# A change to a kernel

A Trainium2 kernel in raw Bass. Each change is traced through the code before it is run; then its result is given, and at the end why.

## The inputs

From the reference program:

~~~python
D_MODEL = 1024
BATCH = 1
SEQ = 128
DEPTH = 2
DEC_BATCH = 1
DEC_SEQ = 512
PAST_LEN = 128
GRID_W = 64
ATTN_WIDTH = 512
N_HEADS = 8
N_KV_HEADS = 2
HEAD_DIM = 64
GQA = N_HEADS // N_KV_HEADS
ROPE_THETA = 10000.0
ROT_PAIRS = HEAD_DIM // 4
Q_BLOCK = 128
SSM_WIDTH = 512
SSM_HEADS = 8
SSM_HEAD_DIM = 64
SSM_GROUPS = 2
SSM_STATE = 64
CONV_W = 5
CHUNK = 128
N_EXPERTS = 16
EC_FACTOR = 2
EXPERT_FF = 1024
EPS = 1e-6
MIX_WIDTH = ATTN_WIDTH + SSM_WIDTH
Q_DIM = N_HEADS * HEAD_DIM
KV_DIM = N_KV_HEADS * HEAD_DIM
BC_DIM = SSM_GROUPS * SSM_STATE
CONV_DIM = SSM_WIDTH + 2 * BC_DIM
IN_DIM = Q_DIM + 2 * KV_DIM + CONV_DIM + SSM_WIDTH + 2 * SSM_HEADS
SPLITS = (Q_DIM, Q_DIM + KV_DIM, Q_DIM + 2 * KV_DIM, Q_DIM + 2 * KV_DIM + CONV_DIM,
          Q_DIM + 2 * KV_DIM + CONV_DIM + SSM_WIDTH)
kernel_name = "hybrid_attn_ssd_ec_diffusion_step"
~~~

The reference program's inputs, by name, type and shape:

~~~text
x_prompt: float32 [1, 128, 1024]
x_sample: float32 [1, 512, 1024]
cache_k: float32 [1, 2, 128, 2, 64]
cache_v: float32 [1, 2, 128, 2, 64]
state_ssm: float32 [1, 2, 2, 8, 64, 64]
c: float32 [1, 1024]
c_ctx: float32 [1024]
norm1: float32 [2, 1024]
norm2: float32 [2, 1024]
ada_w: float32 [2, 1024, 6144]
ada_b: float32 [2, 6144]
w_in: float32 [2, 1024, 2064]
conv_w: float32 [2, 5, 768]
conv_b: float32 [2, 768]
q_norm: float32 [2, 64]
k_norm: float32 [2, 64]
A_log: float32 [2, 2, 8]
dt_bias: float32 [2, 2, 8]
d_skip: float32 [2, 8]
ssm_norm: float32 [2, 512]
w_out: float32 [2, 1024, 1024]
w_router: float32 [2, 1024, 16]
w_gate: float32 [2, 16, 1024, 1024]
w_up: float32 [2, 16, 1024, 1024]
w_down: float32 [2, 16, 1024, 1024]
~~~

## The kernel

This version passes the check below. Parts that the changes do not touch are left out, as marked.

~~~python
from contextlib import ExitStack
import numpy as np
import concourse.bass as bass
from concourse import mybir
F32 = mybir.dt.float32
F32R = mybir.dt.float32r
I32 = mybir.dt.int32
U32 = mybir.dt.uint32
ALU = mybir.AluOpType
ACT = mybir.ActivationFunctionType
AX = mybir.AxisListType
P = 128
D = 1024
KD = D // P
LAYERS = 2
CTX, LAT = 128, 512
TOK = CTX + LAT
NT = TOK // P
HD = 64
HEADS, KVH = 8, 2
GQ = HEADS // KVH
XBC = 768
NC_ = XBC // P
CONV_W = 5
IN_DIM = 2064
C_Q, C_KV, C_XBC, C_Z, C_DT = 0, 512, 768, 1536, 2048
EXP = 16
CAP_L, CAP_C = 64, 16
SLOT = CAP_L + CAP_C
FF = 1024
EPS = 1e-6
GRID_W = 64
R_ADAB, R_N1, R_N2, R_SN, R_CB, R_CW, R_C, VROWS = 0, 48, 56, 64, 68, 74, 104, 120
B_QN, B_KN, B_AL, B_DTB, B_SK, BCOLS = 0, 64, 128, 144, 160, 168
SETS = ((0, 0, CTX), (1, CTX, LAT))
CW = 132
CL = CW + LAT
XL = CL + 4
def conv_cols(t):
    a = 0 if t == 0 else CW + (t - 1) * P
    return slice(a, a + P)
def build(nc, x_prompt, x_sample, cache_k, cache_v, state, vrows, bparams, rope, ada_w, w_in, w_out,
          w_router, w_gate, w_up, w_down, x_res, new_k, new_v, new_h):
    ctx = ExitStack()
    with ctx:
        def sb(name, shape, dt=F32):
            return ctx.enter_context(nc.sbuf_tensor(name, shape, dt))
        xn_dram = nc.dram_tensor("normed_rows", (TOK, D), F32, kind="Internal").ap()
        arena = sb("arena", [P, KD * IN_DIM + KD * D])
        RA = sb("RA", [P, NT * D])
        ident = sb("ident", [P, P])
# ... lines 52 to 59 left out
        mod = sb("mod", [P, 48, 2])
        amp1 = sb("amp1", [P, KD, 2])
        amp2 = sb("amp2", [P, KD, 2])
        silc = sb("silc", [P, KD, 2])
        dtr = sb("dtr", [P, NT, 16])
        dt_ = sb("dt_", [P, NT, 16])
# ... lines 66 to 76 left out
        hst = sb("hst", [P, 2, 2, P])
        wr = sb("wr", [P, KD, EXP])
        ss = sb("ss", [P, 3, NT])
        rs = sb("rs", [P, 3, NT])
# ... lines 81 to 86 left out
        am = sb("am", [P, NT])
        top = sb("top", [P, 2, SLOT])
        topu = sb("topu", [EXP, SLOT], U32)
        col = sb("col", [SLOT, 2, EXP + 1])
        idx_g = sb("idx_g", [SLOT, 1], I32)
        idx_s = sb("idx_s", [SLOT, 1], I32)
        gcur = sb("gcur", [SLOT, 1])
        hold = sb("hold", [P, 1])
        pgate = sb("pgate", [P, 2])
        trunk = ExitStack()
        def tb(name, shape):
            return trunk.enter_context(nc.sbuf_tensor(name, shape, F32))
        RB = tb("RB", [P, KD * TOK])
        RC = tb("RC", [P, NT * D])
        RD = tb("RD", [P, NT * 256])
        RE = tb("RE", [P, NC_ * XL])
        RF = tb("RF", [P, NC_ * CL])
        trunk.close()
        wh = sb("wh", [P, 8, 1024], F32R)
        wl = sb("wl", [P, 8, 1024], F32R)
        xeh = sb("xeh", [P, KD, SLOT], F32R)
        xel = sb("xel", [P, KD, SLOT], F32R)
        hdh = sb("hdh", [P, KD, SLOT], F32R)
        hdl = sb("hdl", [P, KD, SLOT], F32R)
        PS = ctx.enter_context(nc.psum_tensor("PS", [P, 8 * 512], F32))
        def bank(b, n=512):
            return PS[:, b * 512:b * 512 + n]
        x_t = RA[:, :].rearrange("p (t d) -> p t d", t=NT)
        cat = x_t
        hT = RB[:, :].rearrange("p (j s) -> p j s", j=KD)
        q_t = RC[:, 0:NT * 512].rearrange("p (t c) -> p t c", t=NT)
        z_t = RC[:, NT * 512:].rearrange("p (t c) -> p t c", t=NT)
        xr = RC[:, :].rearrange("p (t d) -> p t d", t=NT)
        kv_t = RD[:, :].rearrange("p (t c) -> p t c", t=NT)
        xin = RE[:, :].rearrange("p (c s) -> p c s", c=NC_)
# ... lines 122 to 133 left out
        EW = RB[:, 0:2048].rearrange("p (r c) -> p r c", r=2)
# ... lines 135 to 138 left out
        xw = [RB[:, 0:1024], RB[:, 1024:2048], RB[:, 2560:3584], RB[:, 3584:4608]]
        xg = RA[0:SLOT, 0:D]
        ys = RA[0:SLOT, D:2 * D]
        hid = RA[0:SLOT, 2 * D:3 * D]
        g2r = RA[0:SLOT, 3 * D:4 * D]
        wa = RE[0:EXP, 0:TOK]
        wb = RE[0:EXP, TOK:2 * TOK]
        primes = []
        class Signal:
            def __init__(self, name, per, unit=1, primed=False):
                self.sem = ctx.enter_context(nc.semaphore(name))
                self.per, self.unit = per, unit
                self.one = int(primed)
                if primed:
                    primes.append(self.sem)
            def at(self, l, n):
                return l * (self.per * self.unit) + (n * self.unit + self.one)
        class Chain:
            def __init__(self, eng, name, per):
                self.eng, self.name, self.per, self.n = eng, name, per, 0
                self.sem = ctx.enter_context(nc.semaphore(name))
            def start(self, rnd):
                self.rnd, self.n = rnd, 0
            def link(self, ins):
                self.n += 1
                ins.then_inc(self.sem, 1)
                self.eng.wait_ge(self.sem, self.rnd * self.per + self.n)
            def end(self):
                assert self.n == self.per, f"{self.name}: {self.n} links, {self.per} stated"
        dve_consts = ctx.enter_context(nc.semaphore("dve_consts"))
        pool_consts = ctx.enter_context(nc.semaphore("pool_consts"))
        rope_in = ctx.enter_context(nc.semaphore("rope_in"))
        x_copied = ctx.enter_context(nc.semaphore("x_copied"))
# ... lines 172 to 179 left out
        wout_in = Signal("wout_in", 1, 16)
        ew_in = [Signal(f"ew_in{i}", EXP, 16) for i in range(6)]
        vec_ps = Signal("vec_ps", 1)
        vp_rdy = Signal("vp_rdy", 1)
# ... lines 184 to 236 left out
        UN = NT * HEADS
# ... lines 238 to 251 left out
        kv_out = Signal("kv_out", 2, 16)
        h_out = Signal("h_out", 8, 16, primed=True)
        lg_ps = Signal("lg_ps", 1)
        lg_sub = Signal("lg_sub", 1)
        lg_e = Signal("lg_e", 1)
        aff_rdy = Signal("aff_rdy", 1)
        affT_ps = Signal("affT_ps", 1)
        top_rdy = Signal("top_rdy", 1)
        col_ps = Signal("col_ps", 1)
        col_rdy = Signal("col_rdy", 1)
        idx_rdy = Signal("idx_rdy", EXP + 1)
        idxs_rdy = Signal("idxs_rdy", EXP)
        held = Signal("held", 2 * EXP + 1, primed=True)
        gathered = Signal("gathered", EXP + 1, 16)
        scattered = Signal("scattered", EXP, 16)
        landed = Signal("landed", EXP, primed=True)
        xT_ps = Signal("xT_ps", EXP)
        xm_rdy = Signal("xm_rdy", EXP)
        xh_rdy = Signal("xh_rdy", EXP)
        xl_rdy = Signal("xl_rdy", EXP)
        hi_rdy = Signal("hi_rdy", 24 * EXP)
        lo_dve = Signal("lo_dve", 24 * EXP, primed=True)
        slab_used = Signal("slab_used", 24 * EXP)
        sg_rdy = Signal("sg_rdy", 2 * EXP)
        hm_rdy = Signal("hm_rdy", 2 * EXP)
        ht_ps = Signal("ht_ps", 2 * EXP)
        hh_rdy = Signal("hh_rdy", 2 * EXP)
        hl_rdy = Signal("hl_rdy", 2 * EXP)
        ys_rdy = Signal("ys_rdy", EXP, primed=True)
        g2_ps = Signal("g2_ps", 1)
        g2_rdy = Signal("g2_rdy", 1)
        def slab(j, i):
            half, w = i // 4, i % 4
            a = arena[:, (2 * j + half) * 4096 + w * SLAB:(2 * j + half) * 4096 + (w + 1) * SLAB]
            a = a.rearrange("p (k n) -> p k n", n=512)
            return a, ((half, 2 * w), (half, 2 * w + 1)) if j < 2 else ((0, i), (1, i))
        def lo_value(E, j, i):
            return 24 * E + (8 * j + i + 2)
        def two(a):
            return a.rearrange("p (k n) -> p k n", n=512)
        block = ctx.enter_context(nc.Block())
        def each_layer(eng):
            return eng.Fori(0, LAYERS)
        F_STEP = (0, 1, 2, 3)
        B_STEP = (0, 4, 3, 2)
        @block.sync
        def _(sp):
            sp.dma_start(x_res[0:CTX, :], x_prompt).then_inc(x_copied, 16)
            sp.dma_start(x_res[CTX:TOK, :], x_sample).then_inc(x_copied, 16)
            sp.dma_start(ropes[:, :, :], rope).then_inc(rope_in, 16)
            with each_layer(sp) as l:
                row = lambda a: a[bass.ds(l, 1)]
                sp.wait_ge(lo_dve.sem, lo_dve.at(l, 0))
                sp.dma_start(vr[0:VROWS, :], row(vrows).rearrange("a r c -> (a r) c")).then_inc(vec_in.sem, 16)
                sp.dma_start(bp[:, :], row(bparams).to_broadcast([P, BCOLS])).then_inc(vec_in.sem, 16)
                sp.dma_start(ckv[:, 0, :], row(cache_k).rearrange("a s c -> (a s) c")).then_inc(ckv_in.sem, 16)
                sp.dma_start(ckv[:, 1, :], row(cache_v).rearrange("a s c -> (a s) c")).then_inc(ckv_in.sem, 16)
                sp.dma_start(wr[:, :, :], row(w_router).rearrange("a (k p) e -> p (a k) e", p=P)).then_inc(wr_in.sem, 16)
                sp.wait_ge(h_out.sem, h_out.at(l, 0))
                for r in range(2):
                    for m in range(2):
                        for g in range(2):
                            h = g * GQ + 2 * m
                            src = row(state)[:, r, h:h + 2].rearrange("a h p n -> (a h p) n")
                            sp.dma_start(hst[:, r, m, g * HD:(g + 1) * HD], src).then_inc(h0_in.sem, 16)
                for c in range(8):
                    i = c % 4
                    if c < 4:
                        sp.wait_ge(lo_dve.sem, lo_dve.at(l, 0))
                    else:
                        sp.wait_ge(ada_used.sem, ada_used.at(l, c - 3))
                    sp.dma_start(arena[:, i * 6144:(i + 1) * 6144],
                                 row(ada_w)[:, c * P:(c + 1) * P, :].rearrange("a p n -> (a p) n")
                                 ).then_inc(ada_in[i].sem, 16)
                for hlf in range(2):
                    sp.wait_ge(ada_used.sem, ada_used.at(l, 6 + hlf))
                    k0 = hlf * 4
                    sp.dma_start(arena[:, k0 * IN_DIM:(k0 + 4) * IN_DIM].rearrange("p (k n) -> p k n", k=4),
                                 row(w_in)[:, k0 * P:(k0 + 4) * P, :].rearrange("a (k p) n -> p (a k) n", p=P)
                                 ).then_inc(win_in[hlf].sem, 16)
                sp.wait_ge(ada_used.sem, ada_used.at(l, 8))
                sp.dma_start(arena[:, KD * IN_DIM:].rearrange("p (k n) -> p k n", k=KD),
                             row(w_out).rearrange("a (k p) n -> p (a k) n", p=P)).then_inc(wout_in.sem, 16)
                def expert_part(E, j):
                    place = arena[:, j * 4096:(j + 1) * 4096]
                    if j < 4:
                        w = (w_gate, w_up)[j // 2][bass.ds(E, 1), :, (j % 2) * 512:(j % 2 + 1) * 512]
                        place = place.rearrange("p (k n) -> p k n", n=512)
                    else:
                        w = w_down[bass.ds(E, 1), (j - 4) * 512:(j - 3) * 512, :]
                        place = place.rearrange("p (k n) -> p k n", n=1024)
                    sp.dma_start(place, w.rearrange("a (k p) n -> p (a k) n", p=P)).then_inc(ew_in[j].sem, 16)
                for j in range(6):
                    if j == 0:
                        sp.wait_ge(ip_ps.sem, ip_ps.at(l, 27))
                    elif j == 4:
                        sp.wait_ge(op_ps.sem, op_ps.at(l, NT))
                    expert_part(l * EXP, j)
                with sp.Fori(1, EXP) as e:
                    for j in range(6):
                        sp.wait_ge(lo_dve.sem, lo_value(l * EXP + e - 1, j // 2, 4 * (j % 2) + 3))
                        expert_part(l * EXP + e, j)
            sp.wait_ge(x_copied, 32)
            sp.wait_ge(stored.sem, stored.at(LAYERS, 0))
            sp.wait_ge(kv_out.sem, kv_out.at(LAYERS, 0))
            sp.wait_ge(h_out.sem, h_out.at(LAYERS, 0))
            sp.wait_ge(landed.sem, landed.at(LAYERS, 0))
        @block.tensor
        def _(pe):
            mm = nc.tensor.matmul
            def transpose_groups(l, use, src, base):
                last = None
                for g in range(10):
                    if g >= 8:
                        s = (tg_dve, tg_act)[g % 2]
                        pe.wait_ge(s.sem, s.at(l, use * 5 + 1))
                    b = bank((base + g) % 8)
                    for i in range(4):
                        t, j = (1 + i, g) if g < 8 else (0, (g - 8) * 4 + i)
                        if g == 0:
                            pe.wait_ge(xn_rdy.sem, xn_rdy.at(l, use * NT + t + 1))
                        last = nc.tensor.transpose(b[:, i * P:(i + 1) * P], src[:, t, j * P:(j + 1) * P], ident[:, :])
                    last.then_inc(tg_ps.sem, 1)
            def transposed(l, use):
                pe.wait_ge(tg_dve.sem, tg_dve.at(l, use * 5 + 5))
                pe.wait_ge(tg_act.sem, tg_act.at(l, use * 5 + 5))
            def product(E, j, i):
                _, parts = slab(j, i)
                th, tl = (hdh, hdl) if j == 2 else (xeh, xel)
                pe.wait_ge(lo_dve.sem, lo_value(E, j, i))
                for part, (n, k) in enumerate(parts):
                    o = (2 * j + n) * 512
                    for p_, (tok, wgt) in enumerate(((th, wh), (th, wl), (tl, wh))):
                        last = mm(PS[0:SLOT, o:o + 512], tok[:, k, :], two(wgt[:, i, :])[:, part, :],
                                  start=(k == 0 and p_ == 0), stop=(k == KD - 1 and p_ == 2), skip_group_check=True)
                last.then_inc(slab_used.sem, 1)
            def tokens_in(l, E):
                pe.wait_ge(gathered.sem, E * 16 + l * 16 + 16)
                for j in range(8):
                    o = (6 + j // 4) * 512 + (j % 4) * SLOT
                    last = nc.tensor.transpose(PS[:, o:o + SLOT], xg[:, j * P:(j + 1) * P], ident[0:SLOT, 0:SLOT])
                last.then_inc(xT_ps.sem, 1)
            def hidden(E, n):
                pe.wait_ge(hm_rdy.sem, 2 * E + (n + 1))
                for j in range(4):
                    o = (2 + n) * 512 + j * SLOT
                    last = nc.tensor.transpose(PS[:, o:o + SLOT], hid[:, (4 * n + j) * P:(4 * n + j + 1) * P], ident[0:SLOT, 0:SLOT])
                last.then_inc(ht_ps.sem, 1)
            def down(E):
                pe.wait_ge(ys_rdy.sem, E + 1)
                for i in range(8):
                    if i == 3:
                        hidden(E, 1)
                    if i % 4 == 0:
                        pe.wait_ge(hl_rdy.sem, 2 * E + (i // 4 + 1))
                    product(E, 2, i)
            def gate_up(E):
                pe.wait_ge(xl_rdy.sem, E + 1)
                for i in range(8):
                    product(E, 0, i)
                for i in range(8):
                    product(E, 1, i)
                    if i == 5:
                        hidden(E, 0)
            pe.wait_ge(dve_consts, 4)
            pe.wait_ge(pool_consts, 8)
            with each_layer(pe) as l:
                pe.wait_ge(vec_in.sem, vec_in.at(l, 2))
                nc.tensor.transpose(bank(0, VROWS), vr[0:VROWS, :], ident[0:VROWS, 0:VROWS]).then_inc(vec_ps.sem, 1)
                pe.wait_ge(silc_rdy.sem, silc_rdy.at(l, 1))
                last = None
                for c in range(8):
                    i = c % 4
                    pe.wait_ge(ada_in[i].sem, ada_in[i].at(l, c // 4 + 1))
                    for b in range(3):
                        for q in range(4):
                            a = i * 6144 + (4 * b + q) * 512
                            last = mm(PS[32 * q:32 * q + 2, (1 + b) * 512:(2 + b) * 512], silc[:, c, :], arena[:, a:a + 512],
                                      start=(c == 0), stop=(c == 7), skip_group_check=True)
                    last.then_inc(ada_used.sem, 1)
                pe.wait_ge(rows_act.sem, rows_act.at(l, 1))
# ... lines 433 to 442 left out
                n = 0
                def project(parts):
                    nonlocal n
                    if n >= 8:
                        pe.wait_ge(ip_ev.sem, ip_ev.at(l, n - 7))
                    last = None
                    for o, wdt, lhs, rhs in parts:
                        for k in range(KD):
                            if n == 0 and k == 4:
                                pe.wait_ge(win_in[1].sem, win_in[1].at(l, 1))
                            last = mm(PS[:, (n % 8) * 512 + o:(n % 8) * 512 + o + wdt], lhs(k), rhs(k),
                                      start=(k == 0), stop=(k == KD - 1))
                    last.then_inc(ip_ps.sem, 1)
                    n += 1
# ... lines 457 to 469 left out
                pe.wait_ge(a_rdy.sem, a_rdy.at(l, 1))
                mm(PS[:, 0:40], upto[:, :], adt[:, :, 0:8], start=True, stop=True)
                mm(PS[:, 40:80], since[:, :], adt[:, :, 8:16], start=True, stop=True)
                mm(PS[:, 80:120], ones[:, :], adt[:, :, 0:8], start=True, stop=True)
                mm(PS[:, 120:160], ones[:, :], adt[:, :, 8:16], start=True, stop=True).then_inc(cs_ps.sem, 1)
                pe.wait_ge(h0_in.sem, h0_in.at(l, 8))
                for r in range(2):
# ... lines 477 to 498 left out
                def scores(t):
                    for g in range(2):
                        if t or g:
                            pe.wait_ge(G_ps.sem, G_ps.at(l, 2 * t + g))
                        mm(PS[:, g * P:(g + 1) * P], cv[g * HD:(g + 1) * HD, 4, conv_cols(t)],
                           cv[g * HD:(g + 1) * HD, 5, conv_cols(t)], start=True, stop=True).then_inc(G_ps.sem, 1)
                def cumulated(t):
                    for r in range(2):
                        if t:
                            pe.wait_ge(m_rdy.sem, m_rdy.at(l, 2 * (t - 1) + r + 1))
                        for h in range(8):
                            o = (2 + 2 * r) * 512 + h * P
                            last = nc.tensor.transpose(PS[:, o:o + P], cs[:, r, t, h:h + 1].to_broadcast([P, P]), ident[:, :])
                        last.then_inc(seg_ps.sem, 1)
# ... lines 513 to 559 left out
                def qk(u):
                    t, h = u // HEADS, u % HEADS
                    g, m = h // GQ, h % GQ
                    if u >= 2:
                        pe.wait_ge(p_rdy.sem, p_rdy.at(l, u - 1))
                    o = (u % 2) * 1024
                    for a, n_, k0 in (((0, 512, P), (512, 128, P + 512)) if t else ((0, P, 0),)):
                        last = mm(PS[:, o + a:o + a + n_], qT[g * HD:(g + 1) * HD, m, t * P:(t + 1) * P],
                                  kT[g * HD:(g + 1) * HD, k0:k0 + n_], start=True, stop=True)
                    last.then_inc(s_ps.sem, 1)
# ... lines 570 to 594 left out
                for s in range(2):
                    for j in range(KD):
                        o = (s * KD + j) * P
                        last = nc.tensor.transpose(PS[:, o:o + P], mod[:, 16 + j, s:s + 1].to_broadcast([P, P]), ident[:, :])
                last.then_inc(g1_ps.sem, 1)
# ... lines 600 to 603 left out
                for t in range(NT):
                    if t == 4:
                        pe.wait_ge(op_ev.sem, op_ev.at(l, 1))
                    for hlf in range(2):
                        for k in range(KD):
                            o = (t % 4) * 1024 + hlf * 512
                            w = KD * IN_DIM + k * D + hlf * 512
                            last = mm(PS[:, o:o + 512], hT[:, k, t * P:(t + 1) * P], arena[:, w:w + 512],
                                      start=(k == 0), stop=(k == KD - 1))
                    last.then_inc(op_ps.sem, 1)
                pe.wait_ge(op_ev.sem, op_ev.at(l, NT))
# ... lines 615 to 617 left out
                for t in range(NT):
                    for k in range(KD):
                        last = mm(PS[:, 1024 + t * EXP:1024 + (t + 1) * EXP], hT[:, k, t * P:(t + 1) * P], wr[:, k, :],
                                  start=(k == 0), stop=(k == KD - 1))
                last.then_inc(lg_ps.sem, 1)
                pe.wait_ge(aff_rdy.sem, aff_rdy.at(l, 1))
# ... lines 624 to 627 left out
                for i in range(2):
                    last = nc.tensor.transpose(PS[0:SLOT, 3072 + i * P:3072 + (i + 1) * P], top[:, i, :], ident[:, :])
                last.then_inc(col_ps.sem, 1)
                for s in range(2):
                    for j in range(KD):
                        o = (s * KD + j) * P
                        last = nc.tensor.transpose(PS[:, o:o + P], mod[:, 40 + j, s:s + 1].to_broadcast([P, P]), ident[:, :])
                last.then_inc(g2_ps.sem, 1)
# ... lines 636 to 639 left out
                with pe.Fori(1, EXP) as e:
                    E = l * EXP + e
# ... lines 642 to 644 left out
                down(l * EXP + EXP - 1)
                pe.wait_ge(ys_rdy.sem, ys_rdy.at(l, EXP))
        @block.scalar
        def _(act):
            A = nc.scalar.activation
            def squares(l, use, t, src, out):
                if t:
                    act.wait_ge(ss_rdy.sem, ss_rdy.at(l, use * NT + t))
                A(out, src, ACT.Square, accum_out=ss[:, use, t:t + 1]).then_inc(ss_rdy.sem, 1)
            def move_groups(l, use, amp, shift):
                for g in range(1, 10, 2):
                    act.wait_ge(tg_ps.sem, tg_ps.at(l, use * 10 + g + 1))
                    b = bank(((0, 4, 0)[use] + g) % 8)
                    if g < 8:
                        put(hT[:, g, CTX:TOK], b, amp(g, 1), shift(g, 1)).then_inc(tg_act.sem, 1)
                    else:
                        for i in range(4):
                            last = put(hT[:, 4 + i, 0:CTX], b[:, i * P:(i + 1) * P], amp(4 + i, 0), shift(4 + i, 0))
                        last.then_inc(tg_act.sem, 1)
            def put(out, in_, a, s):
                if a is None:
                    return A(out, in_, ACT.Copy)
                if s is None:
                    return A(out, in_, ACT.Copy, scale=a)
                return A(out, in_, ACT.Identity, scale=a, bias=s)
            def rounded(E, j, i, fresh=False):
                src, _ = slab(j, i)
                if i % 4 == 0:
                    act.wait_ge(ew_in[2 * j + i // 4].sem, E * 16 + 16)
                if not fresh:
                    act.wait_ge(slab_used.sem, 24 * E + (8 * j + i - 7))
                A(two(wh[:, i, :]), src, ACT.Copy).then_inc(hi_rdy.sem, 1)
            def tokens_high(E):
                act.wait_ge(xm_rdy.sem, E + 1)
                A(xeh[:, :, :].rearrange("p (b j) s -> p b (j s)", b=2),
                  PS[:, 3072:4096].rearrange("p (b c) -> p b c", b=2)[:, :, 0:320], ACT.Copy).then_inc(xh_rdy.sem, 1)
            def silu_gate(E, n):
                act.wait_ge(slab_used.sem, 24 * E + (4 * n + 4))
                A(hid[:, n * 512:(n + 1) * 512], PS[0:SLOT, n * 512:(n + 1) * 512], ACT.Silu).then_inc(sg_rdy.sem, 1)
            def hidden_high(E, n):
                act.wait_ge(ht_ps.sem, 2 * E + (n + 1))
                A(hdh[:, 4 * n:4 * n + 4, :].rearrange("p j s -> p (j s)"), PS[:, (2 + n) * 512:(2 + n) * 512 + 320],
                  ACT.Copy).then_inc(hh_rdy.sem, 1)
            def act_down(E, at):
                for i in range(8):
                    rounded(E, 2, i)
                    if i == 1:
                        hidden_high(E, 0)
                    if i in at:
                        at[i]()
                    if i == 6:
                        hidden_high(E, 1)
            def act_gate_up(E, fresh, at):
                for i in range(16):
                    rounded(E, i // 8, i % 8, fresh and i < 8)
                    if i in at:
                        at[i]()
                    if i == 7:
                        silu_gate(E, 0)
                    if i == 11:
                        silu_gate(E, 1)
            act.wait_ge(x_copied, 32)
            with each_layer(act) as l:
# ... lines 708 to 717 left out
                for q in (0, 1):
                    last = A(mrows[32 * q:32 * q + 2, :, :], PS[32 * q:32 * q + 2, 512:2048].rearrange("p (b c) -> p b c", b=3), ACT.Copy)
                last.then_inc(rows_act.sem, 1)
                act.wait_ge(mod_rdy.sem, mod_rdy.at(l, 1))
# ... lines 722 to 724 left out
                def evac(out, in_):
                    nonlocal n
                    act.wait_ge(ip_ps.sem, ip_ps.at(l, n + 1))
                    A(out, in_, ACT.Copy).then_inc(ip_ev.sem, 1)
                    n += 1
                def conv_silu(c):
                    act.wait_ge(conv_rdy.sem, conv_rdy.at(l, c + 1))
                    A(cv[:, c, :], cv[:, c, :], ACT.Silu).then_inc(xs_rdy.sem, 1)
# ... lines 733 to 740 left out
                for t in range(NT):
                    b = bank(n % 8)
                    act.wait_ge(ip_ps.sem, ip_ps.at(l, n + 1))
                    A(kv_t[:, t, :], b[:, 0:256], ACT.Copy)
                    A(dtr[:, t, :], b[:, 256:272], ACT.Copy).then_inc(ip_ev.sem, 1)
                    n += 1
                conv_silu(NC_ - 1)
                for t in range(NT):
                    b = bank(n % 8)
                    act.wait_ge(ip_ps.sem, ip_ps.at(l, n + 1))
                    A(q_t[:, t, :].rearrange("p (m g d) -> p g m d", m=GQ, g=KVH),
                      b.rearrange("p (g m d) -> p g m d", g=KVH, m=GQ), ACT.Copy).then_inc(ip_ev.sem, 1)
                    n += 1
                for t in range(NT):
# ... lines 755 to 764 left out
                for t in range(NT):
                    act.wait_ge(tok_ps.sem, tok_ps.at(l, t + 1))
                    b = 2 + 2 * (t % 3)
                    A(tokx[:, t, :], PS[:, b * 512:b * 512 + 640], ACT.Copy).then_inc(tok_ev.sem, 1)
                for t in range(NT):
                    for r in range(2):
                        act.wait_ge(m_rdy.sem, m_rdy.at(l, 2 * t + r + 1))
                        A(EW[:, r, :], EW[:, r, :], ACT.Exp).then_inc(e_rdy.sem, 1)
                    if t == 0:
                        act.wait_ge(hf_ps.sem, hf_ps.at(l, 1))
                        act.wait_ge(h0_ps.sem, h0_ps.at(l, 1))
                        A(hst[:, :, :, :].rearrange("p r m c -> p (r m c)"), bank(6), ACT.Copy).then_inc(hf_ev.sem, 1)
                    if t:
                        act.wait_ge(y_done.sem, y_done.at(l, t))
# ... lines 779 to 791 left out
                act.wait_ge(qkT_ps.sem, qkT_ps.at(l, 1))
                A(kT, PS[:, 0:768], ACT.Copy).then_inc(qkT_act.sem, 1)
                for t in (3, 4):
                    act.wait_ge(qkT_ps.sem, qkT_ps.at(l, t + 2))
                    A(qT[:, :, t * P:(t + 1) * P], bank(2 + t).rearrange("p (m s) -> p m s", m=GQ), ACT.Copy).then_inc(qkT_act.sem, 1)
                act.wait_ge(qkT_ps.sem, qkT_ps.at(l, 6))
                act.wait_ge(y_done.sem, y_done.at(l, NT))
# ... lines 799 to 817 left out
                A(g1b[:, 0, :], PS[:, 0:1024], ACT.Copy)
                A(g1b[:, 1, :], PS[:, 1024:2048], ACT.Copy).then_inc(g1_rdy.sem, 1)
                sn = lambda j, s: vp[:, R_SN + j - 4:R_SN + j - 3] if j >= 4 else None
                move_groups(l, 1, sn, lambda j, s: None)
# ... lines 822 to 834 left out
                act.wait_ge(stored.sem, stored.at(l, 2 * NT))
                A(g2r[0:CAP_L, :], PS[0:CAP_L, 1024:2048], ACT.Copy)
                A(g2r[CAP_L:SLOT, :], PS[CAP_L:SLOT, 0:1024], ACT.Copy).then_inc(g2_rdy.sem, 1)
                act_gate_up(l * EXP, True, {3: lambda: tokens_high(l * EXP)})
                with act.Fori(1, EXP) as e:
                    E = l * EXP + e
# ... lines 841 to 844 left out
        def _(dve):
            V = nc.vector
# ... lines 847 to 850 left out
            def also(sig, ins, l, n):
                ins.then_inc(sig.sem, 1)
                dve.wait_ge(sig.sem, sig.at(l, n))
            def mean_eps(l, use, t, width):
                i = use * NT + t
                dve.wait_ge(ss_rdy.sem, ss_rdy.at(l, i + 1))
                V.tensor_scalar(rs[:, use, t:t + 1], ss[:, use, t:t + 1], 1.0 / width, EPS, ALU.mult, ALU.add).then_inc(u_rdy.sem, 1)
            def normed(l, use, t, out, src):
                i = use * NT + t
                dve.wait_ge(rstd_rdy.sem, rstd_rdy.at(l, i + 1))
                V.tensor_scalar(out, src, rs[:, use, t:t + 1], None, ALU.mult).then_inc(xn_rdy.sem, 1)
            def move_groups(l, use, amp, shift):
                for g in range(0, 10, 2):
                    dve.wait_ge(tg_ps.sem, tg_ps.at(l, use * 10 + g + 1))
                    b = bank(((0, 4, 0)[use] + g) % 8)
                    if g < 8:
                        put(hT[:, g, CTX:TOK], b, amp(g, 1), shift(g, 1)).then_inc(tg_dve.sem, 1)
                    else:
                        for i in range(4):
                            last = put(hT[:, i, 0:CTX], b[:, i * P:(i + 1) * P], amp(i, 0), shift(i, 0))
                        last.then_inc(tg_dve.sem, 1)
            def put(out, in_, a, s):
                if a is None:
                    return V.tensor_copy(out, in_)
                if s is None:
                    return V.tensor_scalar(out, in_, a, None, ALU.mult)
                return V.tensor_scalar(out, in_, a, s, ALU.mult, ALU.add)
            def column(ch, l, e, i, out, sig):
                ins = V.tensor_scalar(out, col[:, i, bass.ds(e, 1)] if not isinstance(e, int) else col[:, i, e:e + 1],
                                      1.0, None, ALU.mult)
                if sig:
                    ins.then_inc(sig.sem, 1)
            def tokens_in(ch, E):
                dve.wait_ge(xT_ps.sem, E + 1)
                rows = PS[:, 3072:4096].rearrange("p (b c) -> p b c", b=2)[:, :, 0:320].rearrange("p b (j s) -> p b j s", s=SLOT)
                for i, (m, op) in enumerate(((amp2[:, :, :], ALU.mult), (mod[:, 24:32, :], ALU.add))):
                    for st, a, n in ((1, 0, CAP_L), (0, CAP_L, CAP_C)):
                        v = m[:, :, st:st + 1].rearrange("p (b j) s -> p b j s", b=2).broadcast_to([P, 2, 4, n])
                        ins = V.tensor_tensor(rows[:, :, :, a:a + n], rows[:, :, :, a:a + n], v, op)
                    if i == 0:
                        ch.link(ins)
                ins.then_inc(xm_rdy.sem, 1)
            def tokens_low(E):
                dve.wait_ge(xh_rdy.sem, E + 1)
                V.tensor_tensor(xel[:, :, :].rearrange("p (b j) s -> p b (j s)", b=2),
                                PS[:, 3072:4096].rearrange("p (b c) -> p b c", b=2)[:, :, 0:320],
                                xeh[:, :, :].bitcast(F32).rearrange("p (b j) s -> p b (j s)", b=2), ALU.subtract).then_inc(xl_rdy.sem, 1)
            def times_up(E, n):
                dve.wait_ge(sg_rdy.sem, 2 * E + (n + 1))
                dve.wait_ge(slab_used.sem, 24 * E + (12 + 4 * n))
                h_ = hid[:, n * 512:(n + 1) * 512]
                V.tensor_tensor(h_, h_, PS[0:SLOT, (2 + n) * 512:(3 + n) * 512], ALU.mult).then_inc(hm_rdy.sem, 1)
            def hidden_low(E, n):
                dve.wait_ge(hh_rdy.sem, 2 * E + (n + 1))
                r_ = slice(4 * n, 4 * n + 4)
                V.tensor_tensor(hdl[:, r_, :].rearrange("p j s -> p (j s)"), PS[:, (2 + n) * 512:(2 + n) * 512 + 320],
                                hdh[:, r_, :].bitcast(F32).rearrange("p j s -> p (j s)"), ALU.subtract).then_inc(hl_rdy.sem, 1)
            def rest(E, j, i):
                dve.wait_ge(hi_rdy.sem, 24 * E + (8 * j + i + 1))
                src, _ = slab(j, i)
                V.tensor_tensor(two(wl[:, i, :]), src, two(wh[:, i, :].bitcast(F32)), ALU.subtract).then_inc(lo_dve.sem, 1)
            def rows_out(E):
                dve.wait_ge(slab_used.sem, 24 * E + 24)
                dve.wait_ge(idxs_rdy.sem, E + 1)
                dve.wait_ge(landed.sem, E + 1)
                V.scalar_tensor_tensor(ys, PS[0:SLOT, 2048:3072], gcur[:, 0:1], g2r, ALU.mult, ALU.mult).then_inc(ys_rdy.sem, 1)
            def dve_down(ch, l, e, E, at):
                for i in range(8):
                    rest(E, 2, i)
                    if i == 0:
                        dve.wait_ge(landed.sem, E + 1)
                        column(ch, l, e, 1, idx_s[:, :], None)
                        column(ch, l, e, 0, gcur[:, :], idxs_rdy)
# ... lines 924 to 931 left out
            def dve_gate_up(ch, l, e, E, at):
                for i in range(16):
                    rest(E, i // 8, i % 8)
                    if i in at:
                        at[i]()
                    if i == 3:
                        column(ch, l, e + 1, 1, idx_g[:, :], idx_rdy)
                    if i == 14:
                        times_up(E, 0)
# ... lines 941 to 950 left out
            with each_layer(dve) as l:
# ... lines 952 to 968 left out
                for b in range(3):
                    src = bank(4 + b).rearrange("p (i q c) -> p q i c", i=4, q=4)[:, :, :, 0:2]
                    ins = V.tensor_tensor(mod[:, 16 * b:16 * b + 16, :].rearrange("p (q i) s -> p q i s", q=4), src,
                                          vp[:, 16 * b:16 * b + 16].rearrange("p (q i) -> p q i", q=4).unsqueeze(3).broadcast_to([P, 4, 4, 2]), ALU.add)
                link(ins)
# ... lines 974 to 1044 left out
                V.tensor_scalar(ncs[:, :, :, :], cs[:, 0:2, :, :], -1.0, None, ALU.mult)
                V.tensor_tensor(wend[:, :, :, :], cs[:, 2:4, :, :], cs[:, 0:2, :, :], ALU.subtract).then_inc(cs_rdy.sem, 1)
                dve.wait_ge(cs_e.sem, cs_e.at(l, 1))
                for g in range(2):
# ... lines 1049 to 1067 left out
                def exponents(t):
                    for r in range(2):
                        dve.wait_ge(seg_ps.sem, seg_ps.at(l, 2 * t + r + 1))
                        if t:
                            dve.wait_ge(yd_ps.sem, yd_ps.at(l, 2 * (t - 1) + r + 1))
                        for h in range(8):
                            o = (2 + 2 * r) * 512 + h * P
                            ins = V.scalar_tensor_tensor(EW[:, r, h * P:(h + 1) * P], PS[:, o:o + P], ncs[:, r, t, h:h + 1],
                                                         bars[:, r, :], ALU.add, ALU.min)
                        ins.then_inc(m_rdy.sem, 1)
                def weights(t):
                    for r in range(2):
                        dve.wait_ge(e_rdy.sem, e_rdy.at(l, 2 * t + r + 1))
                        for g in range(2):
                            e_ = EW[:, r, g * 512:(g + 1) * 512].rearrange("p (h i) -> p h i", h=GQ)
                            o = g * P
                            ins = V.tensor_tensor(e_, e_, PS[:, o:o + P].unsqueeze(1).broadcast_to([P, GQ, P]), ALU.mult)
                        ins.then_inc(w_rdy.sem, 1)
# ... lines 1086 to 1110 left out
                for u in range(UN + 1):
                    if u < UN:
# ... lines 1113 to 1116 left out
                        V.tensor_reduce(nmax[:, u % 4:u % 4 + 1], PS[:, (u % 2) * 1024:(u % 2) * 1024 + n_], AX.X, ALU.max,
                                        negate=True).then_inc(max_rdy.sem, 1)
                    if u:
                        v = u - 1
# ... lines 1121 to 1149 left out
                link(V.tensor_reduce(am[:, :], lg, AX.X, ALU.max))
                V.tensor_tensor(aff[:, :, :], lg, wide, ALU.subtract).then_inc(lg_sub.sem, 1)
                dve.wait_ge(lg_e.sem, lg_e.at(l, 1))
                link(V.tensor_reduce(am[:, :], aff[:, :, :], AX.X, ALU.add))
# ... lines 1154 to 1173 left out
                V.tensor_scalar(top[0:EXP, 1, 0:CAP_L], topu[:, 0:CAP_L], float(CTX), None, ALU.add)
                V.tensor_scalar(top[0:EXP, 1, CAP_L:SLOT], topu[:, CAP_L:SLOT], 0.0, None, ALU.add).then_inc(top_rdy.sem, 1)
                dve.wait_ge(col_ps.sem, col_ps.at(l, 1))
                also(col_rdy, V.tensor_copy(col[:, :, 0:EXP], PS[0:SLOT, 3072:3328].rearrange("p (i e) -> p i e", i=2)[:, :, 0:EXP]), l, 1)
                chain.end()
                E = l * EXP
# ... lines 1180 to 1183 left out
                with dve.Fori(1, EXP) as e:
                    E = l * EXP + e
# ... lines 1186 to 1189 left out
                E = l * EXP + EXP
# ... lines 1191 to 1193 left out
        def _(pool):
            G = nc.gpsimd
            TT = G.tensor_tensor
            def hold_here(before):
                pool.wait_ge(held.sem, before)
                TT(pgate[:, 0:1], pgate[:, 0:1], pgate[:, 0:1], ALU.add).then_inc(held.sem, 1)
# ... lines 1200 to 1215 left out
            def root(l, use, t):
                i = use * NT + t
                pool.wait_ge(u_rdy.sem, u_rdy.at(l, i + 1))
                TT(rs[:, use, t:t + 1], rs[:, use, t:t + 1], mhalf[:, 0:1], ALU.pow).then_inc(rstd_rdy.sem, 1)
            def gather():
                G.indirect_dma_start(out=xg, out_offset=None, in_=xn_dram[:, :],
                                     in_offset=bass.IndirectOffsetOnAxis(ap=idx_g[:, 0:1], axis=0),
                                     ).then_inc(gathered.sem, 16)
            def scatter(E, before):
                pool.wait_ge(ys_rdy.sem, E + 2)
                hold_here(before)
                G.indirect_dma_start(out=x_res[:, :], out_offset=bass.IndirectOffsetOnAxis(ap=idx_s[:, 0:1], axis=0),
                                     in_=ys, in_offset=None, compute_op=ALU.add).then_inc(scattered.sem, 16)
            def land(E):
                pool.wait_ge(scattered.sem, E * 16 + 16)
                pool.wait_ge(landed.sem, E + 1)
                TT(pgate[:, 1:2], pgate[:, 1:2], pgate[:, 1:2], ALU.add).then_inc(landed.sem, 1)
            with each_layer(pool) as l:
# ... lines 1234 to 1270 left out
                def next_gather(e, before):
                    pool.wait_ge(xT_ps.sem, l * EXP + (e + 1))
                    pool.wait_ge(idx_rdy.sem, idx_rdy.at(l, 2) + e)
                    hold_here(before)
                    gather()
                next_gather(0, held.at(l, 1))
                with pool.Fori(1, EXP) as e:
                    E = l * EXP + e
                    next_gather(e, held.at(l, 0) + 2 * e)
                    scatter(E - 1, held.at(l, 1) + 2 * e)
                    land(E - 1)
                scatter(l * EXP + EXP - 1, held.at(l, 2 * EXP))
                pool.wait_ge(gathered.sem, gathered.at(l, EXP + 1))
                land(l * EXP + EXP - 1)
SLAB = 1024
DVE_LINKS, DVE_FIRST, DVE_LOOP = 108, 1, 1
def rope_table():
    t = np.arange(LAT)
    inv = (10000.0 ** (-np.arange(16, dtype=np.float32) / np.float32(16))).astype(np.float32)
    ang = np.concatenate([(t // GRID_W).astype(np.float32)[:, None] * inv,
                          (t % GRID_W).astype(np.float32)[:, None] * inv], axis=1)
    tab = np.zeros((TOK, 64), np.float32)
    tab[:, 0:32] = 1.0
    tab[CTX:, 0:32] = np.cos(ang)
    tab[CTX:, 32:64] = np.sin(ang)
    return np.ascontiguousarray(tab.reshape(NT, P, 64).transpose(1, 0, 2))
def kernel(**inputs):
    import concourse.bacc as bacc
    from concourse.bass_utils import run_bass_kernel_spmd
    a = {k: np.asarray(v) for k, v in inputs.items()}
    L = LAYERS
    both = lambda v: np.broadcast_to(v.reshape(1, 8, P), (L, 8, P))
# ... lines 1303 to 1322 left out
    args = [nc.dram_tensor(k, v.shape, F32, kind="ExternalInput").ap() for k, v in arrays.items()]
    args += [nc.dram_tensor(k, s, F32, kind="ExternalOutput").ap() for k, s in outs.items()]
    build(nc, *args)
    r = run_bass_kernel_spmd(nc, [arrays], core_ids=[0]).results[0]
    x = np.asarray(r["x_res"])
    return (x[0:CTX].reshape(1, CTX, D), x[CTX:TOK].reshape(1, LAT, D),
            np.asarray(r["new_k"]).reshape(1, L, CTX, KVH, HD), np.asarray(r["new_v"]).reshape(1, L, CTX, KVH, HD),
            np.asarray(r["new_h"]).reshape(1, L, 2, HEADS, HD, HD))
~~~

## The check

Each version is built for the chip and then run in the instruction-level simulator with its race detector on. The run must end, and the outputs must be finite and agree with the reference within bounds. A version can fail by a data race, a semaphore race, a deadlock, NaN or inf, wrong values, a read of memory that it has not written, or a refusal by the build. The simulator fills memory that was never written with NaN and refuses most reads of bytes that still belong to an earlier tile.

## Change 1, to the kernel above

~~~diff
--- before.py
+++ after.py
@@ -102,10 +102,12 @@
         RE = tb("RE", [P, NC_ * XL])
         RF = tb("RF", [P, NC_ * CL])
         trunk.close()
-        wh = sb("wh", [P, 8, 1024], F32R)
-        wl = sb("wl", [P, 8, 1024], F32R)
+        wh = sb("wh", [P, len(SPLIT), 1024], F32R)
+        wl = sb("wl", [P, len(SPLIT), 1024], F32R)
         xeh = sb("xeh", [P, KD, SLOT], F32R)
         xel = sb("xel", [P, KD, SLOT], F32R)
+        xef = sb("xef", [P, KD, SLOT])
+        hdf = sb("hdf", [P, KD, SLOT])
         hdh = sb("hdh", [P, KD, SLOT], F32R)
         hdl = sb("hdl", [P, KD, SLOT], F32R)
         PS = ctx.enter_context(nc.psum_tensor("PS", [P, 8 * 512], F32))
@@ -267,10 +269,12 @@
         landed = Signal("landed", EXP, primed=True)
         xT_ps = Signal("xT_ps", EXP)
         xm_rdy = Signal("xm_rdy", EXP)
+        xf_rdy = Signal("xf_rdy", EXP)
+        hf_rdy = Signal("hf_rdy", 2 * EXP)
         xh_rdy = Signal("xh_rdy", EXP)
         xl_rdy = Signal("xl_rdy", EXP)
-        hi_rdy = Signal("hi_rdy", 24 * EXP)
-        lo_dve = Signal("lo_dve", 24 * EXP, primed=True)
+        hi_rdy = Signal("hi_rdy", 3 * len(SPLIT) * EXP)
+        lo_dve = Signal("lo_dve", 3 * len(SPLIT) * EXP, primed=True)
         slab_used = Signal("slab_used", 24 * EXP)
         sg_rdy = Signal("sg_rdy", 2 * EXP)
         hm_rdy = Signal("hm_rdy", 2 * EXP)
@@ -278,6 +282,7 @@
         hh_rdy = Signal("hh_rdy", 2 * EXP)
         hl_rdy = Signal("hl_rdy", 2 * EXP)
         ys_rdy = Signal("ys_rdy", EXP, primed=True)
+        arena_free = ys_rdy
         g2_ps = Signal("g2_ps", 1)
         g2_rdy = Signal("g2_rdy", 1)
         def slab(j, i):
@@ -285,8 +290,9 @@
             a = arena[:, (2 * j + half) * 4096 + w * SLAB:(2 * j + half) * 4096 + (w + 1) * SLAB]
             a = a.rearrange("p (k n) -> p k n", n=512)
             return a, ((half, 2 * w), (half, 2 * w + 1)) if j < 2 else ((0, i), (1, i))
-        def lo_value(E, j, i):
-            return 24 * E + (8 * j + i + 2)
+        NS = len(SPLIT)
+        def split_count(E, j, i):
+            return E * (3 * NS) + (NS * j + SPLIT.index(i) + 1)
         def two(a):
             return a.rearrange("p (k n) -> p k n", n=512)
         block = ctx.enter_context(nc.Block())
@@ -317,7 +323,7 @@
                 for c in range(8):
                     i = c % 4
                     if c < 4:
-                        sp.wait_ge(lo_dve.sem, lo_dve.at(l, 0))
+                        sp.wait_ge(arena_free.sem, arena_free.at(l, 0))
                     else:
                         sp.wait_ge(ada_used.sem, ada_used.at(l, c - 3))
                     sp.dma_start(arena[:, i * 6144:(i + 1) * 6144],
@@ -349,7 +355,7 @@
                     expert_part(l * EXP, j)
                 with sp.Fori(1, EXP) as e:
                     for j in range(6):
-                        sp.wait_ge(lo_dve.sem, lo_value(l * EXP + e - 1, j // 2, 4 * (j % 2) + 3))
+                        sp.wait_ge(slab_used.sem, 24 * (l * EXP + e - 1) + (4 * j + 4))
                         expert_part(l * EXP + e, j)
             sp.wait_ge(x_copied, 32)
             sp.wait_ge(stored.sem, stored.at(LAYERS, 0))
@@ -376,14 +382,21 @@
                 pe.wait_ge(tg_dve.sem, tg_dve.at(l, use * 5 + 5))
                 pe.wait_ge(tg_act.sem, tg_act.at(l, use * 5 + 5))
             def product(E, j, i):
-                _, parts = slab(j, i)
-                th, tl = (hdh, hdl) if j == 2 else (xeh, xel)
-                pe.wait_ge(lo_dve.sem, lo_value(E, j, i))
+                src, parts = slab(j, i)
+                th, tl, tf = (hdh, hdl, hdf) if j == 2 else (xeh, xel, xef)
+                if i in SPLIT:
+                    pe.wait_ge(lo_dve.sem, split_count(E, j, i) + 1)
+                    at = SPLIT.index(i)
+                    terms = ((th, two(wh[:, at, :])), (th, two(wl[:, at, :])), (tl, two(wh[:, at, :])))
+                else:
+                    if i % 4 == 3:
+                        pe.wait_ge(ew_in[2 * j + i // 4].sem, E * 16 + 16)
+                    terms = ((tf, src),)
                 for part, (n, k) in enumerate(parts):
                     o = (2 * j + n) * 512
-                    for p_, (tok, wgt) in enumerate(((th, wh), (th, wl), (tl, wh))):
-                        last = mm(PS[0:SLOT, o:o + 512], tok[:, k, :], two(wgt[:, i, :])[:, part, :],
-                                  start=(k == 0 and p_ == 0), stop=(k == KD - 1 and p_ == 2), skip_group_check=True)
+                    for p_, (tok, wgt) in enumerate(terms):
+                        last = mm(PS[0:SLOT, o:o + 512], tok[:, k, :], wgt[:, part, :],
+                                  start=(k == 0 and p_ == 0), stop=(k == KD - 1 and p_ == len(terms) - 1), skip_group_check=True)
                 last.then_inc(slab_used.sem, 1)
             def tokens_in(l, E):
                 pe.wait_ge(gathered.sem, E * 16 + l * 16 + 16)
@@ -404,9 +417,11 @@
                         hidden(E, 1)
                     if i % 4 == 0:
                         pe.wait_ge(hl_rdy.sem, 2 * E + (i // 4 + 1))
+                        pe.wait_ge(hf_rdy.sem, 2 * E + (i // 4 + 1))
                     product(E, 2, i)
             def gate_up(E):
                 pe.wait_ge(xl_rdy.sem, E + 1)
+                pe.wait_ge(xf_rdy.sem, E + 1)
                 for i in range(8):
                     product(E, 0, i)
                 for i in range(8):
@@ -668,16 +683,20 @@
                     return A(out, in_, ACT.Copy, scale=a)
                 return A(out, in_, ACT.Identity, scale=a, bias=s)
             def rounded(E, j, i, fresh=False):
+                if i not in SPLIT:
+                    return
                 src, _ = slab(j, i)
                 if i % 4 == 0:
                     act.wait_ge(ew_in[2 * j + i // 4].sem, E * 16 + 16)
                 if not fresh:
                     act.wait_ge(slab_used.sem, 24 * E + (8 * j + i - 7))
-                A(two(wh[:, i, :]), src, ACT.Copy).then_inc(hi_rdy.sem, 1)
+                A(two(wh[:, SPLIT.index(i), :]), src, ACT.Copy).then_inc(hi_rdy.sem, 1)
             def tokens_high(E):
                 act.wait_ge(xm_rdy.sem, E + 1)
                 A(xeh[:, :, :].rearrange("p (b j) s -> p b (j s)", b=2),
                   PS[:, 3072:4096].rearrange("p (b c) -> p b c", b=2)[:, :, 0:320], ACT.Copy).then_inc(xh_rdy.sem, 1)
+                A(xef[:, :, :].rearrange("p (b j) s -> p b (j s)", b=2),
+                  PS[:, 3072:4096].rearrange("p (b c) -> p b c", b=2)[:, :, 0:320], ACT.Copy).then_inc(xf_rdy.sem, 1)
             def silu_gate(E, n):
                 act.wait_ge(slab_used.sem, 24 * E + (4 * n + 4))
                 A(hid[:, n * 512:(n + 1) * 512], PS[0:SLOT, n * 512:(n + 1) * 512], ACT.Silu).then_inc(sg_rdy.sem, 1)
@@ -685,6 +704,8 @@
                 act.wait_ge(ht_ps.sem, 2 * E + (n + 1))
                 A(hdh[:, 4 * n:4 * n + 4, :].rearrange("p j s -> p (j s)"), PS[:, (2 + n) * 512:(2 + n) * 512 + 320],
                   ACT.Copy).then_inc(hh_rdy.sem, 1)
+                A(hdf[:, 4 * n:4 * n + 4, :].rearrange("p j s -> p (j s)"), PS[:, (2 + n) * 512:(2 + n) * 512 + 320],
+                  ACT.Copy).then_inc(hf_rdy.sem, 1)
             def act_down(E, at):
                 for i in range(8):
                     rounded(E, 2, i)
@@ -906,9 +927,12 @@
                 V.tensor_tensor(hdl[:, r_, :].rearrange("p j s -> p (j s)"), PS[:, (2 + n) * 512:(2 + n) * 512 + 320],
                                 hdh[:, r_, :].bitcast(F32).rearrange("p j s -> p (j s)"), ALU.subtract).then_inc(hl_rdy.sem, 1)
             def rest(E, j, i):
-                dve.wait_ge(hi_rdy.sem, 24 * E + (8 * j + i + 1))
+                if i not in SPLIT:
+                    return
+                dve.wait_ge(hi_rdy.sem, split_count(E, j, i))
                 src, _ = slab(j, i)
-                V.tensor_tensor(two(wl[:, i, :]), src, two(wh[:, i, :].bitcast(F32)), ALU.subtract).then_inc(lo_dve.sem, 1)
+                at = SPLIT.index(i)
+                V.tensor_tensor(two(wl[:, at, :]), src, two(wh[:, at, :].bitcast(F32)), ALU.subtract).then_inc(lo_dve.sem, 1)
             def rows_out(E):
                 dve.wait_ge(slab_used.sem, 24 * E + 24)
                 dve.wait_ge(idxs_rdy.sem, E + 1)
@@ -1283,6 +1307,7 @@
                 pool.wait_ge(gathered.sem, gathered.at(l, EXP + 1))
                 land(l * EXP + EXP - 1)
 SLAB = 1024
+SPLIT = (0, 1, 2, 4, 5, 6)
 DVE_LINKS, DVE_FIRST, DVE_LOOP = 108, 1, 1
 def rope_table():
     t = np.arange(LAT)
~~~

### Trace

1. Hunks in order.
 - `wh`, `wl` shrink from 8 to `len(SPLIT)` = 6 slots; `xef`, `hdf` are new F32 buffers [128, 8, 80].
 - `xf_rdy` (16 per layer) and `hf_rdy` (32 per layer) are new; `hi_rdy`, `lo_dve` now count 288 per layer.
 - `arena_free` aliases `ys_rdy`; `split_count` replaces `lo_value`.
 - SP: the first `ada_w` loads wait on `arena_free`; expert reloads wait on `slab_used`.
 - PE: `product` uses three F32R terms for i in SPLIT, one F32 term from the arena for i = 3, 7; `down` and `gate_up` get extra waits.
 - ACT: `rounded` skips 3 and 7; `tokens_high` and `hidden_high` each gain a second Copy out of PSUM (banks 6, 7 and banks 2, 3).
 - DVE: `rest` skips 3 and 7.

2. Do the split counts agree? `split_count` = 18E + 6j + index + 1. E=0, j=0, i=0 gives 1, the first `hi_rdy` increment; E=0, j=1, i=4 gives 6+3+1 = 10, and the tenth rounded slab is that one. E=31, j=2, i=6 gives 558+12+5+1 = 576 = 2·288. `lo_dve` is primed, so PE adds 1. SP's remaining `lo_dve.at(l, 0)` is 289 at l=1, exactly one plus layer 0's 288. Counts hold.

3. Is a `wh` slot overwritten early? Slot index(i) is last used by the same i one j earlier. `rounded` waits `24 * E + (8 * j + i - 7)`: for E=1, j=0, i=0 that is 17, and product (0, 2, 0) is number 17. For j=2, i=6 it is 24E+15, product (1,6). `wl` follows through `hi_rdy`. The PE still increments `slab_used` on every product, 24 per expert, so these values keep their meaning.

4. Can SP refill a part still in use? Part p = 2j + half holds products 8j+4·half .. +3, ending at count 4p+4. The wait is `24 * (l * EXP + e - 1) + (4 * j + 4)`: part 0 at 4, part 5 at 24. PE reads of slabs 3 and 7 are the last products of their parts, so they are covered. ACT and DVE reads of the split slabs precede through `lo_dve`, which PE waited for. Between layers, `arena_free.at(1, 0)` = 17 = prime plus 16 `rows_out`, and `rows_out` waits `24 * E + 24`. The reload is ordered after the last product.

5. Does PE see loaded bytes for i = 3, 7? `pe.wait_ge(ew_in[2 * j + i // 4].sem, E * 16 + 16)` names the part holding that slab and the full increment of that load; the next load on that semaphore needs this very product. Closed by that line.

6. Operands and accumulation: `src` and `xef`/`hdf` are both F32, in SBUF, at most 512 moving columns. For j<2, start falls on slab 0 (k=0); slab 3 carries k=6,7 and, with one term, stop at k=7. For j=2, slab 7 carries k=7 for both halves. No start is lost or repeated.

7. Space and aliasing. Trunk bytes: 20480+20480+5120+15552+15456 = 77088. The new overlay: 2·24576 + 6·2560 = 64512, so it stays inside. Offsets move: `wl` 24576–49152, `xeh` 49152, `xel` 51712, `xef` 54272, `hdf` 56832, `hdh` 59392, `hdl` 61952. `wa`/`wb` lie at 46080–51200, now under `wl` slot 5 and `xeh`. Does ACT write `xeh` while DVE still uses `wb`? `tokens_high` waits `xm_rdy`, set by DVE after the selection, and the Trainium skill's ScalarE/VectorE queues are strict FIFO. At the layer's end the last scatter waits `ys_rdy`, hence all products. No fault seen.

8. Who writes `xef`, `hdf` before the first read? ACT writes `xef` with `xf_rdy`; PE waits `xf_rdy` ≥ E+1 in `gate_up`. `hdf` half n has `hf_rdy`, and `down` waits 2E+1 at i=0 and 2E+2 at i=4; slab 3 reads k=3 in half 0, slab 7 reads k=7 in half 1. Overwrites for E+1 follow transposes queued later on PE. The same waits keep PE from rewriting banks 2, 3, 6, 7 before the added Copies have read them.

9. Could it deadlock? `hidden_high(E, 1)` comes after `rounded(E, 2, 6)`, which needs 24E+15, already reached before `down`. PE at i=4 needs that half, while DVE's need comes from `hh_rdy`. `silu_gate(E, 0)` needs 24E+4, i.e. slabs 0–2 split plus the load. `dve_down` is partly left out, but the removed work only removes waits. No cycle in the printed lines.

10. What runs beside the added Copies? In `hidden_high`, the first Copy reads `PS[:, (2 + n) * 512:(2 + n) * 512 + 320]` and does `.then_inc(hh_rdy.sem, 1)`. ACT then goes straight to the `hdf` Copy of the same 320 columns, with no wait between. DVE's `hidden_low` has only `dve.wait_ge(hh_rdy.sem, 2 * E + (n + 1))` and reads exactly those columns. So for E=0, n=0: `hh_rdy` = 1 releases the DVE read of bank 2 while ACT begins its second read of bank 2, all 128 partitions. Does any line order the pair? `hf_rdy` is waited on by PE only; `hl_rdy` by PE only. None does.

11. The same in `tokens_high`: `xh_rdy` = 1 fires after the `xeh` Copy; ACT begins the `xef` Copy of banks 6, 7, while `tokens_low` waits only `xh_rdy` and subtracts from the same banks. `xf_rdy` goes to PE. This pair comes earlier, in expert 0. Formerly ACT had finished with the banks when DVE was released.

12. Are two reads harmless? The Trainium skill on PSUM says two different engines on one bank and quadrant raise a collision error, ScalarE read against VectorE read included, and readers mostly get wrong data. The printed code keeps to it elsewhere: `mrows` takes only quadrants 0 and 1 on ACT. Bytes alone would be read-read and benign; bank conflict is the rule that is broken.

13. Weighing: counts, refills, aliasing, accumulation and first writes close. The unordered ACT and DVE accesses to banks 6 and 7, then 2 and 3, do not, and overlap is the natural schedule since both are released by the same increment. The forecast is a PSUM bank conflict at expert 0's `xef` Copy against `tokens_low`; the remaining doubt is whether the detector counts two reads.

Verdict before the run: it fails with a data race (chance of passing: 37 in 100).

### Result

The version failed with a data race.

~~~text
PsumBankConflict: PSUM bank conflict (core 0): DVE READ(PS) and the earlier Activation READ(PS) both use PSUM bank 6, partitions 0-31, and nothing orders them: the earlier instruction is Activation instruction #222 and engine DVE is only synchronized with Activation instructions through #221.
Prior Instruction I-3505 : ACT Activation out=[dt.float32@xef_set:[[640, 128], [1, 640]]] in=[dt.float32@PS_set+3072:[[4096, 128], [512, 2], [1, 320]], 0, 1, 0] func=ActivationFunctionType.Copy  update:S[xf_rdy]++1
Current Instruction I-5206 : DVE TensorTensor wait:S[xh_rdy]>=R[DVE_tmp_5193] out=[dt.float32r@xel_set:[[640, 128], [1, 640]]] in=[dt.float32@PS_set+3072:[[4096, 128], [512, 2], [1, 320]], dt.float32@xeh_set:[[640, 128], [1, 640]]] op=AluOpType.subtract  update:S[xl_rdy]++1
~~~

## Trying a fix

Step 11 found this fault: Activation #222 is the `xef` Copy signalling `xf_rdy`, while DVE's `xel` subtraction waits `xh_rdy`, ordering only through #221; both read bank 6. Step 10's `hdf`/`hidden_low` pair has the same slip. DVE must wait for each second Copy.

~~~diff
--- before.py
+++ after.py
@@ -914,4 +914,5 @@
             def tokens_low(E):
                 dve.wait_ge(xh_rdy.sem, E + 1)
+                dve.wait_ge(xf_rdy.sem, E + 1)
                 V.tensor_tensor(xel[:, :, :].rearrange("p (b j) s -> p b (j s)", b=2),
                                 PS[:, 3072:4096].rearrange("p (b c) -> p b c", b=2)[:, :, 0:320],
@@ -924,4 +925,5 @@
             def hidden_low(E, n):
                 dve.wait_ge(hh_rdy.sem, 2 * E + (n + 1))
+                dve.wait_ge(hf_rdy.sem, 2 * E + (n + 1))
                 r_ = slice(4 * n, 4 * n + 4)
                 V.tensor_tensor(hdl[:, r_, :].rearrange("p j s -> p (j s)"), PS[:, (2 + n) * 512:(2 + n) * 512 + 320],
~~~

`xf_rdy` and `hf_rdy` come from the last ACT reads of banks 6, 7 and 2, 3, so DVE reads only after both Copies. The counts match PE's own waits on these signals. ACT issues each second Copy directly after the first with no wait between, so no new cycle appears. No space or increment changes. The remaining doubt is a later fault hidden by this early stop, in the moved overlay or in left-out lines. Chance of passing: 86 in 100.

The patched version passed the check.

The run confirms that the two added DVE waits remove the reported conflict; the patched version was not run on a chip. It cures the fault. The kept `xh_rdy` and `hh_rdy` waits become redundant, since the later ACT increments cover them. The patch gives up the overlap of each DVE subtraction with the second Copy, which is the unsafe overlap. The `hidden_low` wait mends the other printed place, but no run tested it alone.

## Why change 1 failed

The deciding rule is on the Trainium skill's PSUM page, and the message applies it: two engines may not use one bank and quadrant unordered, reads included. Before the change each place had a single ACT Copy, and that Copy carried the increment the DVE waited for. On a chip the page reports `PSUM_COLLISION` and mostly wrong data for overlapping reads, so a chip run would likely be harmed (not run).

The trace in hindsight. Steps 10 to 12 decided it; step 11 named the exact pair, and named it as the earlier one. Recounted: `split_count` ends at 576, the new overlay is 64512 bytes against 77088, and the `ys_rdy` wait at the second layer is 17; these hold. Step 13's phrase "both are released by the same increment" is wrong by the code: `xh_rdy` releases the DVE, while the ACT `xef` Copy has no wait and follows the first Copy in queue order. Step 13's doubt, "whether the detector counts two reads", is settled: it does. Step 9's phrase "the removed work only removes waits" is too wide: for slabs 3 and 7 `rest` also drops its `lo_dve` increment, which the counts of step 2 allow for. Step 9 admits that `dve_down` is partly left out, and step 7 places `wa` and `wb` by their view lines while the selection code itself is left out. The pair in step 10 is real by the code but was not reported; the patched version orders both pairs, since the DVE now also waits for `xf_rdy` and `hf_rdy`.

To carry over. When a second PSUM access is added after the instruction whose semaphore releases another engine to the same bank and quadrant, check that the release follows the last access, even when both sides only read.
